# A change to a kernel

A Trainium2 kernel in raw Bass. Each change is traced through the code before it is run; then its result is given, and at the end why.

## The inputs

From the reference program:

~~~python
D_MODEL = 2048
BATCH = 1
SEQ = 256
DEPTH = 2
N_EVEN = (DEPTH + 1) // 2
N_ODD = DEPTH // 2
RMS_EPS = 1e-6
HG_HEADS = 8
HG_KDIM = 128
HG_VDIM = D_MODEL // 2 // HG_HEADS
HG_CHUNK = 64
HG_K_TOTAL = HG_HEADS * HG_KDIM
HG_V_TOTAL = HG_HEADS * HG_VDIM
SB_HEADS = 8
SB_HEAD_DIM = D_MODEL // 2 // SB_HEADS
SB_BLOCK = 128
SB_TOTAL = SB_HEADS * SB_HEAD_DIM
AB_SIZES = (HG_K_TOTAL, HG_K_TOTAL, HG_V_TOTAL, HG_V_TOTAL, SB_TOTAL, SB_TOTAL, SB_TOTAL)
AB_IN_DIM = sum(AB_SIZES)
AB_SPLITS = tuple(int(v) for v in np.cumsum(AB_SIZES)[:-1])
MIX_WIDTH = HG_V_TOTAL + SB_TOTAL
POOL_WINDOWS = (2, 4, 8, 16)
N_POOL_GROUPS = len(POOL_WINDOWS)
POOL_GROUP = D_MODEL // N_POOL_GROUPS
FFN_HIDDEN = -(-8 * D_MODEL // (3 * 256)) * 256
kernel_name = 'hgrn2_stickbreak_pool_hybrid'
_drawn_inputs = setup_inputs
def setup_inputs(seed: int = 0) -> dict:
    key = jax.random.key(seed)
    ks = jax.random.split(key, 14)
    f32 = jnp.float32
    nrm = lambda k, shape, fan_in: jax.random.normal(k, shape, f32) * (fan_in ** -0.5)
    return {
        'x': jax.random.normal(ks[0], (BATCH, SEQ, D_MODEL), f32),
        'mix_norm': 1.0 + 0.02 * jax.random.normal(ks[1], (DEPTH, D_MODEL), f32),
        'ffn_norm': 1.0 + 0.02 * jax.random.normal(ks[2], (DEPTH, D_MODEL), f32),
        'final_norm': 1.0 + 0.02 * jax.random.normal(ks[3], (D_MODEL,), f32),
        'ab_w_in': nrm(ks[4], (N_EVEN, D_MODEL, AB_IN_DIM), D_MODEL),
        'lb_logits': 0.1 * jax.random.normal(ks[5], (N_EVEN + 1, HG_K_TOTAL), f32),
        'hg_out_norm': 1.0 + 0.02 * jax.random.normal(ks[6], (N_EVEN, HG_VDIM), f32),
        'ab_w_out': nrm(ks[7], (N_EVEN, MIX_WIDTH, D_MODEL), MIX_WIDTH),
        'pool_w': nrm(ks[8], (N_ODD, N_POOL_GROUPS, POOL_GROUP, POOL_GROUP), POOL_GROUP),
        'pool_scale': 1.0 + 0.02 * jax.random.normal(ks[9], (N_ODD, D_MODEL), f32),
        'ffn_w_gate': nrm(ks[10], (DEPTH, D_MODEL, FFN_HIDDEN), D_MODEL),
        'ffn_w_up': nrm(ks[11], (DEPTH, D_MODEL, FFN_HIDDEN), D_MODEL),
        'ffn_w_down': nrm(ks[12], (DEPTH, FFN_HIDDEN, D_MODEL), FFN_HIDDEN),
    }
def setup_inputs(seed=0):
    import zlib
    import numpy as np
    out = dict(_drawn_inputs(seed))
    spreads = {}
    factors = {'mix_norm': 2.741,
     'ffn_norm': 3.272,
     'final_norm': 2.939,
     'lb_logits': 8.0,
     'hg_out_norm': 6.301,
     'pool_scale': 4.78}
    for name, (base, spread) in spreads.items():
        noise = np.random.default_rng([zlib.crc32(name.encode()), seed]).standard_normal(out[name].shape)
        drawn = base * np.exp(spread * noise) if base else spread * noise
        out[name] = __import__('jax').numpy.asarray(drawn.astype(out[name].dtype))
    for name, factor in factors.items():
        out[name] = (out[name] * factor).astype(out[name].dtype)
    return out
~~~

## The kernel

This version passes the check below. Parts that the changes do not touch are left out, as marked.

~~~python
from contextlib import ExitStack, contextmanager
import concourse.bass as bass
from concourse import mybir
F32 = mybir.dt.float32
F32R = mybir.dt.float32r
U32 = mybir.dt.uint32
ALU = mybir.AluOpType
ACT = mybir.ActivationFunctionType
AX = mybir.AxisListType
P = 128
TOKENS = 256
D = 2048
DT = D // P
FFN = 5632
HEADS = 8
PAIRS = HEADS // 2
EPS = 1e-6
RING = 4
COLS = 256
DEPTH = 8
SLOT = DEPTH * COLS
QA, FA, IA, GA, QB, KB, VB = (1024 * n for n in range(7))
UNITS = (4, 4, 3)
WIDE = 512
# ... lines 25 to 35 stand in the diff
FFN_SLOTS = 8 * UNIT_ALL + 4 * UNIT_ALL
FFN_JOBS = 2 * UNIT_ALL + 4 * len(UNITS)
# ... lines 38 to 47 left out
V_MIX, V_FFN, V_LB, V_HGN, V_ALL = 0, 32, 64, 80, 81
# ... lines 49 to 54 left out
class Count:
    def __init__(self, base, stride=0, i=0):
        self.base, self.stride, self.i = base, stride, i
    def __add__(self, k):
        return Count(self.base + k, self.stride, self.i)
    def times(self, k):
        return Count(self.base * k, self.stride * k, self.i)
    def lap(self):
        return Count(self.base // RING, self.stride // RING, self.i)
    @property
    def place(self):
        assert self.stride % RING == 0
        return self.base % RING
    @property
    def parity(self):
        assert self.stride % 2 == 0
        return self.base % 2
    @property
    def value(self):
        return self.base + self.i * self.stride if self.stride else self.base
def need(eng, semaphore, count):
    v = count.value if isinstance(count, Count) else count
    if not (isinstance(v, int) and v <= 0):
        eng.wait_ge(semaphore, v)
class Chain:
    def __init__(self, eng, sem):
        self.eng, self.sem, self.base, self.n, self.used = eng, sem, 0, 0, 0
    def link(self, ins):
        ins.then_inc(self.sem, 1)
        self.n += 1
    def settle(self):
        self.eng.wait_ge(self.sem, self.base + self.n)
# ... lines 87 to 102 left out
def trunk(nc, x, mix_norm, ffn_norm, final_norm, ab_w_in, lb_logits, hg_out_norm, ab_w_out,
          pool_w, pool_scale, w_gate, w_up, w_down, out):
    with ExitStack() as ctx:
        def sb(name, shape, dt=F32):
            return ctx.enter_context(nc.sbuf_tensor(name, shape, dt))
        def sem(name):
            return ctx.enter_context(nc.semaphore(name))
        def semaphores(name, n):
            return [sem(f"{name}{i}") for i in range(n)]
        raw = sb("raw", [P, RING, SLOT])
        hi = sb("hi", [P, RING, SLOT], F32R)
        lo = sb("lo", [P, RING, SLOT], F32R)
        xn = sb("xn", [P, 2, D])
        act = sb("act", [P, DT, 2, TOKENS], F32R)
        mid = sb("mid", [P, DT, 2, TOKENS], F32R)
        ident = sb("ident", [P, P])
        ones = sb("ones", [P, P])
        vecs = sb("vecs", [P, V_ALL])
        vrows = sb("vrows", [P, P])
        lbs = sb("lbs", [P, 2, HEADS])
        eps = sb("eps", [P, 1])
        norms = sb("norms", [P, 5, 2])
        rows = norms[:, N_MIX0, :]
        ssq = sb("ssq", [P, 2, 4])
        z_scale = sb("z_scale", [P, 2, 2])
        rstd = sb("rstd", [P, TOKENS])
# ... lines 129 to 131 left out
        lmask = sb("lmask", [P, LEVELS, 64])
        work = sb("work", [P, 5904])
# ... lines 134 to 139 stand in the diff
        att_own = work[:, 2048:2560].rearrange("p (g t) -> p g t", g=4)
        att_cross = work[:, 2560:2816].rearrange("p (h t) -> p h t", h=2)
        W2 = 386
        sg = work[:, 2816:2816 + 772]
        kp = work[:, 3588:3588 + 772]
# ... lines 145 to 153 stand in the diff
        zt = [sig, hid]
        window = work[:, 2048:3584].rearrange("p (g t) -> p g t", g=GROUPS)
# ... lines 156 to 158 left out
        aux = ctx.enter_context(nc.psum_tensor("aux", [P, 4, 512], F32))
        def start_bank(n):
# ... lines 161 to 167 stand in the diff
        hi_ready = sem("hi_ready")
# ... lines 169 to 171 left out
        vec_T = sem("vec_T")
        vecs_ready = sem("vecs_ready")
        lb_diff = sem("lb_diff")
# ... lines 175 to 181 stand in the diff
        q_sig = sem("q_sig")
# ... lines 183 to 187 left out
        lo_ready = sem("lo_ready")
        job_emptied = sem("job_emptied")
        row_rstd = sem("row_rstd")
        diag_ready = sem("diag_ready")
        rstd_bc = sem("rstd_bc")
        z_scale_made = sem("z_scale_made")
        divided = sem("divided")
        h_ready = sem("h_ready")
        sb_out = sem("sb_out")
        w_ready = sem("w_ready")
# ... lines 198 to 200 left out
        hg_o = sem("hg_o")
        hg_out = sem("hg_out")
        q_ready = sem("q_ready")
        g_ready = sem("g_ready")
        windows_made = sem("windows_made")
# ... lines 206 to 212 stand in the diff
        level_done = sem("level_done")
        diag_done = sem("diag_done")
        hg_pv = sem("hg_pv")
# ... lines 216 to 218 left out
        vec_loaded = sem("vec_loaded")
# ... lines 220 to 226 left out
        hid_made = sem("hid_made")
# ... lines 228 to 245 stand in the diff
                dst = raw[:, s.place, 0:size].rearrange("p (k c) -> p k c", k=depth)
# ... lines 247 to 264 stand in the diff
                        load(Count(s0 + 2 * m + i), wide_rows(ab_w_out[0], row + WIDE * i, WIDE * m), 4)
            sp.wait_ge(hg_out, PAIRS)
            sp.dma_start(across, pool_scale[0].partition_broadcast(P)).then_inc(scale_loaded, 16)
# ... lines 268 to 290 left out
        def _(pool):
# ... lines 292 to 328 left out
            tiles = ((0, 2 * P), (2 * P, P))
# ... lines 330 to 347 left out
        def _(sc):
            def copy(out_, in_):
                return nc.scalar.copy(out_, in_)
            def split(s):
                need(sc, raw_loaded[s.place], (s.lap() + 1).times(16))
                need(sc, slot_used, s + (1 - RING))
                copy(hi[:, s.place, :], raw[:, s.place, :]).then_inc(hi_ready, 1)
            def take_cross(s, job):
                need(sc, slot_used, s + 1)
                need(sc, job_emptied, job)
                copy(cross[:], bank(job)[:, :, TOKENS:]).then_inc(cross_ready, 1)
            def sigmoid(out_, in_, scale=1.0):
# ... lines 360 to 413 stand in the diff
                        sc.wait_ge(z_done, p + 1)
                        sigmoid(sg2[:, :, 0:P], aux[:, 1:3, 0:P], z_scale[:, 0, 0:1])
# ... lines 416 to 426 stand in the diff
                    need(sc, divided, p.times(3) + (PAIRS + 1))
                    sigmoid(k, k).then_inc(f_sig, 1)
# ... lines 429 to 437 stand in the diff
            def hg_last(p, j):
                if j == 0:
                    need(sc, level_done, p.times(LEVELS + 1) + (LEVELS + 1))
                    copy(att_cross, aux[:, 2, 0:2 * P].rearrange("p (h t) -> p h t", h=2)).then_inc(cross_att, 1)
# ... lines 442 to 445 left out
                if j == 2:
                    need(sc, hg_mean, p + 1)
                    root(suf, aux[:, 3, :].rearrange("p (h t) -> p h t", h=2), 1.0 / P).then_inc(hg_rms, 1)
                if j == 3:
                    need(sc, hg_o, p + 1)
# ... lines 451 to 457 stand in the diff
                    hg_last(Count(-1, 1, i), j)
            def take_hi(k, dst, gain):
                sc.wait_ge(turned, k + 1)
                if gain is None:
                    copy(dst, aux[:, 2:4, :].rearrange("p b (d t) -> p (b d) t", t=TOKENS)).then_inc(turn_hi, 1)
# ... lines 463 to 494 left out
            for layer, (s_ffn, j_ffn) in enumerate(((S_FFN0, J_FFN0), (S_FFN1, J_FFN1))):
# ... lines 496 to 506 left out
                for g, (s0, j0, u0, n) in enumerate(ffn_groups(s_ffn, j_ffn)):
# ... lines 508 to 528 left out
                    last = g == len(UNITS) - 1
# ... lines 530 to 547 left out
        def _(ve):
            V = nc.vector
            chain = Chain(ve, dve_chain)
            def mul(out_, a, b):
                return V.tensor_tensor(out_, a, b, ALU.mult)
            def split(s):
                need(ve, hi_ready, s + 1)
                V.tensor_tensor(lo[:, s.place, :], raw[:, s.place, :], hi[:, s.place, :].bitcast(F32),
                                ALU.subtract).then_inc(lo_ready, 1)
            def empty(out_, s, job, crosses):
                need(ve, cross_ready, crosses + 1)
                V.tensor_tensor(out_, bank(job)[:, :, 0:TOKENS], cross[:], ALU.add).then_inc(job_emptied, 1)
            def divide(a, job):
                need(ve, job_emptied, job + 1)
                mul(a, a, rstd2).then_inc(divided, 1)
            def add_residual(s, job, m):
# ... lines 564 to 585 stand in the diff
            V.reciprocal(rows, rows).then_inc(row_rstd, 1)
            ve.wait_ge(row_rstd, 1)
            for h in range(2):
                V.tensor_scalar(diag[:, h, :], ident[:], rows[:, h:h + 1], None, ALU.mult).then_inc(diag_ready, 1)
# ... lines 590 to 621 stand in the diff
                            chain.link(V.tensor_tensor(a, a, tri[:, 1:2, :].to_broadcast((P, 2, P)), ALU.max))
                            chain.link(V.tensor_tensor(b, b, tri[:, 0:1, :].to_broadcast((P, 2, P)), ALU.mult))
                        chain.settle()
                        chain.link(V.tensor_tensor_scan(cum[:, ::-1], kp[:, ::-1], reset[:, ::-1], 0.0,
# ... lines 626 to 633 stand in the diff
                h, n = 1 << lv, TOKENS >> lv
                X, Q, K, A, B = (halves(a, lv) for a in (xl[lv % 2], q, k, pre, suf))
# ... lines 636 to 639 left out
                mul(X[:, :, 1, :], Q[:, :, 1, :], A[:, :, 1, :]).then_inc(x_level, 1)
# ... lines 641 to 647 left out
            def keep_level(lv):
# ... lines 649 to 652 left out
                V.copy_predicated(o, m.bitcast(U32), d).then_inc(level_kept, 1)
            def hg_own(p, j):
                s, job = p.times(HG_SLOTS) + (S_HG + j), p.times(HG_JOBS) + (J_HG + j // 2)
# ... lines 656 to 663 stand in the diff
                    for c in range(2):
                        head = one(p.times(2) + c)
                        chain.link(V.tensor_scalar(pre[:, c, :], k[:, c, :], lbs[:, 1, head], lbs[:, 0, head],
                                                   ALU.mult, ALU.add))
# ... lines 668 to 676 stand in the diff
                    need(ve, q_ready, p + 1)
                elif j == 5:
                    need(ve, diag_done, p + 1)
                    chain.link(mul(att_own, aux[:, 3, :].rearrange("p (g t) -> p g t", g=4),
# ... lines 681 to 694 stand in the diff
                    mul(gate, gate, vT).then_inc(g_ready, 1)
# ... lines 696 to 708 left out
            def hg_last(p, j):
                if j == 0:
                    keep_level(LEVELS - 1)
                if j == 2:
# ... lines 713 to 718 left out
                    for c in range(2):
                        ins = V.scalar_tensor_tensor(xl[0][:, c, :], xl[0][:, c, :], vecs[:, V_HGN:V_HGN + 1],
# ... lines 721 to 723 left out
                    ins.then_inc(hg_o, 1)
                if j == 3:
                    need(ve, hg_hi, p + 1)
                    V.tensor_tensor(mid[:, tiles_of(p), 1, :], xl[0], mid[:, tiles_of(p), 0, :].bitcast(F32),
# ... lines 728 to 734 stand in the diff
                        need(ve, level_done, Count(LEVELS - (LEVELS + 1), LEVELS + 1, i))
# ... lines 736 to 738 left out
            def take_lo(k, dst, gain):
                ve.wait_ge(turn_hi, k + 1)
                if gain is None:
                    V.tensor_tensor(dst[:, :, 1, :], aux[:, 2:4, :].rearrange("p b (d t) -> p (b d) t", t=TOKENS),
                                    dst[:, :, 0, :].bitcast(F32), ALU.subtract).then_inc(turn_taken, 1)
                    return
                for d in range(4):
                    ins = V.scalar_tensor_tensor(dst[:, d, 1, :],
# ... lines 747 to 762 left out
            def gate_out(job, u, norm):
                for h in range(2):
                    ve.wait_ge(gate_sig, 2 * u + h + 1)
                    ins = V.scalar_tensor_tensor(hid[:, h, :], bank(job)[:, h, :], norms[:, norm, h:h + 1],
# ... lines 767 to 886 left out
        def _(pe):
            mm = nc.tensor.matmul
            def slot(s, job, rhs, k0, depth, first, last):
                if first:
                    need(pe, job_emptied, job + (-1))
                need(pe, lo_ready, s + 1)
                for c in range(2):
                    for n in range(depth):
                        at = n * COLS + c * P
                        mm(bank(job)[:, c, :], hi[:, s.place, at:at + P], rhs[:, k0 + n, :, :],
                           start=(first and n == 0), stop=False)
                        ins = mm(bank(job)[:, c, TOKENS:], lo[:, s.place, at:at + P], rhs[:, k0 + n, 0, :],
                                 start=False, stop=(last and n == depth - 1))
# ... lines 900 to 964 stand in the diff
                if lv == 1:
                    need(pe, cross_att, p)
                X = xl[lv % 2]
                for h in range(2):
# ... lines 969 to 971 left out
                    for n in range(2):
                        tile = X[:, h, n * P:(n + 1) * P]
                        upper = tile.rearrange("p (n two j) -> p n two j", two=2, j=1 << lv)[:, :, 1, :]
                        ins = mm(aux[:, 1 + lv % 2, (2 * h + n) * 64:(2 * h + n + 1) * 64], tile, upper,
                                 start=True, stop=True)
# ... lines 977 to 986 stand in the diff
                                     q[:, h, n * P:(n + 1) * P], start=True, stop=True)
                    ins.then_inc(diag_done, 1)
# ... lines 989 to 997 stand in the diff
                    level(p, 4)
                    level(p, 5)
            def hg_last(p, j):
                if j == 0:
                    level(p, 6)
                    level(p, 7)
# ... lines 1004 to 1012 stand in the diff
                    need(pe, hg_sq, p + 1)
                    mm(aux[:, 3, :], ones[:], xl[0].rearrange("p h t -> p (h t)"), start=True, stop=True
# ... lines 1015 to 1040 stand in the diff
                    for h in range(2):
                        at = (d % 2) * TOKENS + h * P
                        ins = turn(aux[:, 2 + d // 2, at:at + P], src[:, h, d * P:(d + 1) * P])
                ins.then_inc(turned, 1)
            def turn_hidden(layer, u, job):
                pe.wait_ge(job_emptied, job + 1)
# ... lines 1047 to 1049 left out
            def mix(g):
                if g == 0:
                    pe.wait_ge(windows_made, 2 * GROUPS)
                pe.wait_ge(job_emptied, J_POOL + g + 1)
# ... lines 1054 to 1125 left out
~~~

## The check

Each version is built for the chip and then run in the instruction-level simulator with its race detector on. The run must end, and the outputs must be finite and agree with the reference within bounds. A version can fail by a data race, a semaphore race, a deadlock, NaN or inf, wrong values, a read of memory that it has not written, or a refusal by the build. The simulator fills memory that was never written with NaN and refuses most reads of bytes that still belong to an earlier tile.

## Change 1, to the kernel above

~~~diff
--- before.py
+++ after.py
@@ -25,11 +25,13 @@
 WINDOWS = (2, 4, 8, 16)
 GROUPS = len(WINDOWS)
 SPILL = 16
-HG_LINKS = 29
+HG_LINKS = 30
 LEVELS = 7
-SB_SLOTS, SB_JOBS = 6, 3
+S_V, J_V = (0, 12), (0, 5)
+S_QK, J_QK = (4, 8, 16, 20), (1, 3, 6, 8)
 HG_SLOTS, HG_JOBS = 8, 4
-S_HG, J_HG = SB_SLOTS * PAIRS, SB_JOBS * PAIRS
+S_HG, J_HG = 24, 10
+X_HG = 2 * PAIRS
 S_OUTB, J_OUTB = S_HG + HG_SLOTS * PAIRS, J_HG + HG_JOBS * PAIRS
 S_OUTA, J_OUTA = S_OUTB + 8, J_OUTB + 4
 UNIT_ALL = sum(UNITS)
@@ -134,6 +136,7 @@
         def pair(a):
             return work[:, a:a + 512].rearrange("p (c t) -> p c t", c=2)
         q, k, vT = pair(0), pair(512), pair(1024)
+        values = work[:, 1024:2048].rearrange("p (h s v) -> p h s v", h=4, s=2)
         vnat = work[:, 1536:2048].rearrange("p (h s v) -> p h s v", h=2, s=2)
         att = work[:, 2048:2816].rearrange("p (h b t) -> p h b t", h=2, b=3)
         att_sb = work[:, 2048:2816].rearrange("p (h t) -> p h t", h=2)
@@ -145,9 +148,9 @@
         cum = work[:, 4360:4360 + 772]
         reset = work[:, 5132:5132 + 772]
         sg2, kp2, reset2 = (a.rearrange("p (h w) -> p h w", h=2) for a in (sg, kp, reset))
-        pre, suf, gate = pair(2816), pair(3328), pair(4864)
+        pre, suf, gate = pair(5376), pair(3328), pair(4864)
         xl = [pair(3840), pair(4352)]
-        diag = work[:, 1536:1792].rearrange("p (h t) -> p h t", h=2)
+        diag = work[:, 2048:2304].rearrange("p (h t) -> p h t", h=2)
         junk = mid[:, 0:4, :, :].rearrange("p a b t -> p (a b t)")
         sig = work[:, 0:1024].rearrange("p (h d) -> p h d", h=2)
         hid = work[:, 1024:2048].rearrange("p (h d) -> p h d", h=2)
@@ -161,7 +164,7 @@
             return (main if n < 4 else aux)[:, n % 4, :].rearrange("p (c t) -> p c t", c=2)
         def bank(job):
             return main[:, 2 * job.parity:2 * job.parity + 2, :]
-        x_loaded, raw_loaded = semaphores("x_loaded", 2), semaphores("raw_loaded", RING)
+        x_loaded, raw_loaded = semaphores("x_loaded", 4), semaphores("raw_loaded", RING)
         out_scaled = semaphores("out_scaled", 4)
         ident_made = sem("ident_made")
         pads_made = sem("pads_made")
@@ -175,7 +178,6 @@
         lb_ready = sem("lb_ready")
         h_hi = sem("h_hi")
         wt_ready = sem("wt_ready")
-        vnat_ready = sem("vnat_ready")
         sb_hi = sem("sb_hi")
         sb_sig = sem("sb_sig")
         f_sig = sem("f_sig")
@@ -206,7 +208,6 @@
         mix_done = sem("mix_done")
         slot_used = sem("slot_used")
         x_T = sem("x_T")
-        v_T = sem("v_T")
         w_T = sem("w_T")
         sb_pv = sem("sb_pv")
         z_done = sem("z_done")
@@ -228,18 +229,17 @@
         x_mixed = sem("x_mixed")
         scale_loaded = sem("scale_loaded")
         x_gained = sem("x_gained")
+        raw_first = sem("raw_first")
+        hi_first = sem("hi_first")
+        lo_first = sem("lo_first")
         final_loaded = sem("final_loaded")
         block = ctx.enter_context(nc.Block())
         @block.sync
         def _(sp):
-            rows_of = [(mix_norm.rearrange("l (t p) -> (l t) p", p=P), V_MIX, 32),
-                       (ffn_norm.rearrange("l (t p) -> (l t) p", p=P), V_FFN, 32),
-                       (lb_logits.rearrange("l (t p) -> (l t) p", p=P), V_LB, 16),
-                       (hg_out_norm, V_HGN, 1)]
-            for h in range(2):
-                sp.dma_start(xn[:, h, :], x[0, h * P:(h + 1) * P, :]).then_inc(x_loaded[h], 16)
-            for src, at, n in rows_of:
-                sp.dma_start(vrows[at:at + n, :], src).then_inc(vec_loaded, 16)
+            x_rows = x[0].rearrange("(h p) d -> p h d", p=P)
+            def load_x(c):
+                sp.dma_start(xn[:, :, WIDE * c:WIDE * (c + 1)], x_rows[:, :, WIDE * c:WIDE * (c + 1)]
+                             ).then_inc(x_loaded[c], 16)
             def load(s, src, depth):
                 need(sp, lo_ready, s + (1 - RING))
                 size = depth * src.shape[-1]
@@ -247,18 +247,32 @@
                 sp.dma_start(dst, src).then_inc(raw_loaded[s.place], 16)
             def block_rows(w, row, depth, col):
                 return w[row:row + depth * P, bass.ds(col, COLS)].rearrange("(k p) c -> p k c", p=P)
-            for p in range(PAIRS):
-                for n, part in enumerate((QB, KB, VB)):
-                    for half in range(2):
-                        load(Count(SB_SLOTS * p + 2 * n + half),
-                             block_rows(ab_w_in[0], 1024 * half, DEPTH, part + COLS * p), DEPTH)
+            def wide_rows(w, row, col, depth=4):
+                return w[row:row + depth * P, col:col + WIDE].rearrange("(k p) c -> p k c", p=P)
+            def first_half(a):
+                return raw[:, 0, 1024 * a:1024 * (a + 1)].rearrange("p (k c) -> p k c", k=2)
+            load_x(0)
+            sp.dma_start(first_half(0), wide_rows(ab_w_in[0], 0, VB, 2)).then_inc(raw_first, 16)
+            load_x(1)
+            sp.dma_start(first_half(1), wide_rows(ab_w_in[0], 2 * P, VB, 2)).then_inc(raw_loaded[0], 16)
+            load(Count(1), wide_rows(ab_w_in[0], WIDE, VB), 4)
+            for k in (2, 3):
+                load_x(k)
+                load(Count(k), wide_rows(ab_w_in[0], WIDE * k, VB), 4)
+            for v in range(2):
+                if v == 1:
+                    for k in range(4):
+                        load(Count(S_V[v] + k), wide_rows(ab_w_in[0], WIDE * k, VB + WIDE * v), 4)
+                for p in (2 * v, 2 * v + 1):
+                    for n, part in enumerate((QB, KB)):
+                        for half in range(2):
+                            load(Count(S_QK[p] + 2 * n + half),
+                                 block_rows(ab_w_in[0], 1024 * half, DEPTH, part + COLS * p), DEPTH)
             with sp.Fori(1, PAIRS + 1) as p:
                 for n, part in enumerate((FA, QA, IA, GA)):
                     for half in range(2):
                         load(Count(S_HG + 2 * n + half - HG_SLOTS, HG_SLOTS, p),
                              block_rows(ab_w_in[0], 1024 * half, DEPTH, p * COLS + (part - COLS)), DEPTH)
-            def wide_rows(w, row, col):
-                return w[row:row + WIDE, col:col + WIDE].rearrange("(k p) c -> p k c", p=P)
             for s0, row in ((S_OUTB, 1024), (S_OUTA, 0)):
                 for m in range(4):
                     for i in range(2):
@@ -360,54 +374,47 @@
                 return nc.scalar.activation(out_, in_, ACT.Sigmoid, scale=scale)
             def root(out_, in_, scale):
                 return nc.scalar.activation(out_, in_, ACT.Sqrt, bias=eps[:, 0:1], scale=scale)
+            for src, at, n in ((mix_norm.rearrange("l (t p) -> (l t) p", p=P), V_MIX, 32),
+                               (ffn_norm.rearrange("l (t p) -> (l t) p", p=P), V_FFN, 32),
+                               (lb_logits.rearrange("l (t p) -> (l t) p", p=P), V_LB, 16),
+                               (hg_out_norm, V_HGN, 1)):
+                sc.dma_start(vrows[at:at + n, :], src).then_inc(vec_loaded, 16)
             sc.wait_ge(vec_T, 1)
             copy(vecs[:], aux[:, 3, 0:V_ALL]).then_inc(vecs_ready, 1)
             sc.wait_ge(vecs_ready, 1)
-            for n in range(8):
-                sc.wait_ge(x_T, n + 1)
-                for c in range(2):
-                    ins = nc.scalar.mul(act[:, 2 * n + c, 0, :], start_bank(n)[:, c, :],
-                                        vecs[:, V_MIX + 2 * n + c:V_MIX + 2 * n + c + 1])
+            def h_hi_of(c):
+                sc.wait_ge(x_T, c + 1)
+                for d in range(4):
+                    ins = nc.scalar.mul(act[:, 4 * c + d, 0, :], start_bank(2 * c + d // 2)[:, d % 2, :],
+                                        vecs[:, V_MIX + 4 * c + d:V_MIX + 4 * c + d + 1])
                 ins.then_inc(h_hi, 1)
-                if n == 3:
-                    split(Count(0))
+            h_hi_of(0)
+            sc.wait_ge(raw_first, 16)
+            copy(hi[:, 0, 0:1024], raw[:, 0, 0:1024]).then_inc(hi_first, 1)
+            h_hi_of(1)
+            sc.wait_ge(raw_loaded[0], 16)
+            copy(hi[:, 0, 1024:], raw[:, 0, 1024:]).then_inc(hi_ready, 1)
             split(Count(1))
+            h_hi_of(2)
             split(Count(2))
+            h_hi_of(3)
+            split(Count(3))
             for h in range(2):
-                sc.wait_ge(x_loaded[h], 16)
-                if h:
+                if h == 0:
+                    for c in range(4):
+                        sc.wait_ge(x_loaded[c], 16)
+                else:
                     sc.wait_ge(row_sq, 1)
                 nc.scalar.activation(junk, xn[:, h, :], ACT.Square, accum_out=rows[:, h:h + 1]).then_inc(row_sq, 1)
-            split(Count(3))
             sc.wait_ge(ident_made, 1)
             sc.wait_ge(row_sq, 2)
             root(rows, rows, 1.0 / D).then_inc(row_rms, 1)
             sc.wait_ge(lb_diff, 1)
             sigmoid(lbs[:, 0, :], lbs[:, 1, :]).then_inc(lb_ready, 1)
-            def values():
-                v_of = aux[:, 0, :].rearrange("p (h s v) -> p h s v", h=2, s=2)
-                for n in range(2):
-                    ins = nc.scalar.mul(vnat[:, :, n, :], v_of[:, :, n, :], rows[:, n:n + 1])
-                ins.then_inc(vnat_ready, 1)
-            def sb_last(p, j):
-                if j == 0:
-                    sc.wait_ge(w_T, p + 1)
-                    copy(att_sb, aux[:, 1:3, 0:3 * P]).then_inc(wt_ready, 1)
-                    sc.wait_ge(v_T, p + 1)
-                    if p == 0:
-                        sc.wait_ge(row_rstd, 1)
-                    values()
-                if j == 1:
-                    sc.wait_ge(sb_pv, p + 1)
-                    copy(mid[:, 8 + 2 * p:10 + 2 * p, 0, :], aux[:, 3, :].rearrange("p (h t) -> p h t", h=2)
-                         ).then_inc(sb_hi, 1)
-            for p in range(PAIRS):
-                for j in range(SB_SLOTS):
-                    s, job = Count(SB_SLOTS * p + j), Count(SB_JOBS * p + j // 2)
-                    if j % 2:
-                        take_cross(s, job)
-                    split(s + RING)
-                    if j == 4:
+            def sb_after(s):
+                for p in range(PAIRS):
+                    done = S_QK[p] + 4
+                    if s == done:
                         if p == 0:
                             sc.wait_ge(pads_made, 1)
                             sc.wait_ge(z_scale_made, 2)
@@ -416,11 +423,27 @@
                         sigmoid(sg2[:, :, P + 1:W2 - 1], aux[:, 1:3, P:3 * P], z_scale[:, 0, 1:2])
                         sigmoid(kp2[:, :, 0:P], aux[:, 1:3, 0:P], z_scale[:, 1, 0:1])
                         sigmoid(kp2[:, :, P + 1:W2 - 1], aux[:, 1:3, P:3 * P], z_scale[:, 1, 1:2]).then_inc(sb_sig, 1)
-                    if p > 0:
-                        sb_last(p - 1, j)
+                    if s == done + 2:
+                        sc.wait_ge(w_T, p + 1)
+                        copy(att_sb, aux[:, 1:3, 0:3 * P]).then_inc(wt_ready, 1)
+                    if s == done + 3:
+                        sc.wait_ge(sb_pv, p + 1)
+                        copy(mid[:, 8 + 2 * p:10 + 2 * p, 0, :], aux[:, 3, :].rearrange("p (h t) -> p h t", h=2)
+                             ).then_inc(sb_hi, 1)
+            for v in range(2):
+                for c in range(4):
+                    split(Count(S_V[v] + c + RING))
+                    sb_after(S_V[v] + c)
+                for p in (2 * v, 2 * v + 1):
+                    for j in range(4):
+                        s = S_QK[p] + j
+                        if j % 2:
+                            take_cross(Count(s), Count(J_QK[p] + j // 2))
+                        split(Count(s + RING))
+                        sb_after(s)
             def hg_own(p, j):
                 s, job = p.times(HG_SLOTS) + (S_HG + j), p.times(HG_JOBS) + (J_HG + j // 2)
-                if j % 2:
+                if j in (1, 3, 7):
                     take_cross(s, job)
                 split(s + RING)
                 if j == 1:
@@ -429,9 +452,6 @@
                 if j == 3:
                     need(sc, divided, p.times(3) + (PAIRS + 2))
                     sigmoid(q, xl[1]).then_inc(q_sig, 1)
-                if j == 6:
-                    need(sc, v_T, p + (PAIRS + 1))
-                    values()
                 if j == 7:
                     need(sc, divided, p.times(3) + (PAIRS + 3))
                     sigmoid(vT, gate).then_inc(g_sig, 1)
@@ -451,7 +471,7 @@
                     copy(mid[:, tiles_of(p), 0, :], xl[0]).then_inc(hg_hi, 1)
             for j in range(HG_SLOTS):
                 hg_own(Count(0), j)
-                sb_last(PAIRS - 1, j)
+                sb_after(S_HG + j)
             with sc.Fori(1, PAIRS) as i:
                 for j in range(HG_SLOTS):
                     hg_own(Count(0, 1, i), j)
@@ -564,22 +584,28 @@
                 need(ve, slot_used, s + 1)
                 xs = xn[:, :, WIDE * m:WIDE * (m + 1)]
                 V.tensor_tensor(xs, xs, bank(job), ALU.add).then_inc(job_emptied, 1)
-            def h_lo(n):
-                ve.wait_ge(h_hi, n + 1)
-                for c in range(2):
-                    ins = V.scalar_tensor_tensor(act[:, 2 * n + c, 1, :], start_bank(n)[:, c, :],
-                                                 vecs[:, V_MIX + 2 * n + c:V_MIX + 2 * n + c + 1],
-                                                 act[:, 2 * n + c, 0, :].bitcast(F32), ALU.mult, ALU.subtract)
-                    if c == 0:
+            def h_lo(c):
+                ve.wait_ge(h_hi, c + 1)
+                for d in range(4):
+                    ins = V.scalar_tensor_tensor(act[:, 4 * c + d, 1, :], start_bank(2 * c + d // 2)[:, d % 2, :],
+                                                 vecs[:, V_MIX + 4 * c + d:V_MIX + 4 * c + d + 1],
+                                                 act[:, 4 * c + d, 0, :].bitcast(F32), ALU.mult, ALU.subtract)
+                    if d < 3:
                         chain.link(ins)
                 ins.then_inc(h_ready, 1)
-            for n in range(4):
-                h_lo(n)
-            split(Count(0))
-            for n in range(4, 8):
-                h_lo(n)
-            for n in range(1, 4):
-                split(Count(n))
+            h_lo(0)
+            ve.wait_ge(hi_first, 1)
+            V.tensor_tensor(lo[:, 0, 0:1024], raw[:, 0, 0:1024], hi[:, 0, 0:1024].bitcast(F32),
+                            ALU.subtract).then_inc(lo_first, 1)
+            h_lo(1)
+            ve.wait_ge(hi_ready, 1)
+            V.tensor_tensor(lo[:, 0, 1024:], raw[:, 0, 1024:], hi[:, 0, 1024:].bitcast(F32),
+                            ALU.subtract).then_inc(lo_ready, 1)
+            split(Count(1))
+            h_lo(2)
+            split(Count(2))
+            h_lo(3)
+            split(Count(3))
             V.tensor_tensor(lbs[:, 1, :], vecs[:, V_LB:V_LB + HEADS], vecs[:, V_LB + HEADS:V_LB + 2 * HEADS],
                             ALU.subtract).then_inc(lb_diff, 1)
             ve.wait_ge(row_rms, 1)
@@ -590,32 +616,10 @@
             for n, sign in enumerate((1.0, -1.0)):
                 V.tensor_scalar(z_scale[:, n, :], rows, sign * float(P) ** -0.5, None, ALU.mult
                                 ).then_inc(z_scale_made, 1)
-            def sb_last(p, j):
-                if j == 1:
-                    ve.wait_ge(sb_hi, p + 1)
-                    V.tensor_tensor(mid[:, 8 + 2 * p:10 + 2 * p, 1, :],
-                                    aux[:, 3, :].rearrange("p (h t) -> p h t", h=2),
-                                    mid[:, 8 + 2 * p:10 + 2 * p, 0, :].bitcast(F32), ALU.subtract).then_inc(sb_out, 1)
-            for p in range(PAIRS):
-                for j in range(SB_SLOTS):
-                    s, job = Count(SB_SLOTS * p + j), Count(SB_JOBS * p + j // 2)
-                    if j == 1:
-                        need(ve, z_done, p)
-                        empty(q, s, job, job)
-                    if j == 3:
-                        if p == 0:
-                            ve.wait_ge(rstd_bc, 1)
-                            chain.link(V.tensor_copy(rstd[:], aux[:, 3, 0:TOKENS]))
-                            ve.wait_ge(lb_ready, 1)
-                            chain.link(V.tensor_scalar(lbs[:, 1, :], lbs[:, 0, :], -1.0, 1.0, ALU.mult, ALU.add))
-                            chain.settle()
-                        empty(k, s, job, job)
-                        divide(k, job)
-                    if j == 5:
-                        need(ve, v_T, p)
-                        empty(vT, s, job, job)
-                    split(s + RING)
-                    if j == 4:
+            def sb_after(s):
+                for p in range(PAIRS):
+                    done = S_QK[p] + 4
+                    if s == done:
                         ve.wait_ge(sb_sig, p + 1)
                         for at in (0, P + 1 + P):
                             a, b = kp2[:, :, at:at + P], sg2[:, :, at:at + P]
@@ -626,8 +630,47 @@
                                                         ALU.mult, ALU.add))
                         chain.settle()
                         mul(sg[:, 0:2 * W2 - 1], sg[:, 0:2 * W2 - 1], cum[:, 1:2 * W2]).then_inc(w_ready, 1)
-                    if p > 0:
-                        sb_last(p - 1, j)
+                    if s == done + 3:
+                        ve.wait_ge(sb_hi, p + 1)
+                        V.tensor_tensor(mid[:, 8 + 2 * p:10 + 2 * p, 1, :],
+                                        aux[:, 3, :].rearrange("p (h t) -> p h t", h=2),
+                                        mid[:, 8 + 2 * p:10 + 2 * p, 0, :].bitcast(F32), ALU.subtract).then_inc(sb_out, 1)
+            def keep_values(dst, s, job, width):
+                need(ve, slot_used, s + 1)
+                for n in range(2):
+                    ins = V.tensor_scalar(dst[:, :, n, :],
+                                          bank(job)[:, n, 0:width].rearrange("p (h v) -> p h v", v=P),
+                                          rows[:, n:n + 1], None, ALU.mult)
+                    if n == 0:
+                        chain.link(ins)
+                ins.then_inc(job_emptied, 1)
+            for v in range(2):
+                for c in range(4):
+                    s = S_V[v] + c
+                    if c == 3:
+                        ve.wait_ge(row_rstd, 1)
+                        need(ve, sb_pv, 2 * v)
+                        keep_values(values, Count(s), Count(J_V[v]), WIDE)
+                    split(Count(s + RING))
+                    sb_after(s)
+                for p in (2 * v, 2 * v + 1):
+                    for j in range(4):
+                        s = S_QK[p] + j
+                        job, crosses = Count(J_QK[p] + j // 2), Count(2 * p + j // 2)
+                        if j == 1:
+                            need(ve, z_done, p)
+                            empty(q, Count(s), job, crosses)
+                        if j == 3:
+                            if p == 0:
+                                ve.wait_ge(rstd_bc, 1)
+                                chain.link(V.tensor_copy(rstd[:], aux[:, 3, 0:TOKENS]))
+                                ve.wait_ge(lb_ready, 1)
+                                chain.link(V.tensor_scalar(lbs[:, 1, :], lbs[:, 0, :], -1.0, 1.0, ALU.mult, ALU.add))
+                                chain.settle()
+                            empty(k, Count(s), job, crosses)
+                            divide(k, job)
+                        split(Count(s + RING))
+                        sb_after(s)
             def halves(a, lv):
                 return a.rearrange("p h (n two j) -> p (h n) two j", two=2, j=1 << lv)
             def level(p, lv):
@@ -656,8 +699,8 @@
                 if j == 1:
                     need(ve, diag_done, p)
                     if p.stride == 0:
-                        ve.wait_ge(w_T, PAIRS)
-                    empty(k, s, job, job)
+                        ve.wait_ge(z_done, PAIRS)
+                    empty(k, s, job, p.times(3) + X_HG)
                     divide(k, job)
                     split(s + RING)
                     need(ve, f_sig, p + 1)
@@ -668,9 +711,11 @@
                     chain.settle()
                     V.tensor_scalar(k, pre, -1.0, 1.0, ALU.mult, ALU.add).then_inc(f_ready, 1)
                 elif j == 3:
-                    empty(xl[1], s, job, job)
+                    empty(xl[1], s, job, p.times(3) + (X_HG + 1))
                     divide(xl[1], job)
                     split(s + RING)
+                    if p.stride == 0:
+                        ve.wait_ge(w_T, PAIRS)
                     chain.link(V.memset(suf, 1.0))
                     need(ve, q_sig, p + 1)
                     mul(q, q, xl[1]).then_inc(q_ready, 1)
@@ -681,14 +726,16 @@
                                    ident[:].unsqueeze(1).to_broadcast((P, 4, P))))
                     chain.settle()
                     level(p, 2)
-                    need(ve, v_T, p + PAIRS)
-                    empty(vT, s, job, job)
+                    if p.stride == 0:
+                        ve.wait_ge(sb_pv, PAIRS)
+                    need(ve, hg_pv, p)
+                    keep_values(vnat, s, job, COLS)
                     level(p, 3)
                     split(s + RING)
                 elif j == 7:
                     level(p, 6)
                     level(p, 7)
-                    empty(gate, s, job, job)
+                    empty(gate, s, job, p.times(3) + (X_HG + 2))
                     divide(gate, job)
                     split(s + RING)
                     need(ve, g_sig, p + 1)
@@ -728,7 +775,7 @@
                                     ALU.subtract).then_inc(hg_out, 1)
             for j in range(HG_SLOTS):
                 hg_own(Count(0), j)
-                sb_last(PAIRS - 1, j)
+                sb_after(S_HG + j)
             with chain.loop(1, PAIRS, HG_LINKS) as i:
                 for j in range(HG_SLOTS):
                     if j == 0:
@@ -900,65 +947,103 @@
                 ins.then_inc(slot_used, 1)
             def turn(out_, in_):
                 return nc.tensor.transpose(out_, in_, ident[:])
-            def turn_x(n, h):
-                for c in range(2):
-                    ins = turn(start_bank(n)[:, c, h * P:(h + 1) * P], xn[:, h, (2 * n + c) * P:(2 * n + c + 1) * P])
-                return ins
-            pe.wait_ge(ident_made, 1)
-            pe.wait_ge(x_loaded[0], 16)
-            for n in range(7):
-                turn_x(n, 0)
-            pe.wait_ge(vec_loaded, 4 * 16)
-            nc.tensor.transpose(aux[:, 3, 0:V_ALL], vrows[0:V_ALL, :], ident[0:V_ALL, 0:V_ALL]).then_inc(vec_T, 1)
-            pe.wait_ge(x_loaded[1], 16)
-            for n in range(7):
-                turn_x(n, 1).then_inc(x_T, 1)
-            pe.wait_ge(vecs_ready, 1)
-            turn_x(7, 0)
-            turn_x(7, 1).then_inc(x_T, 1)
-            def weigh(o, h, a00, a01, a11, **kw):
-                mm(o[:, 0:P], vnat[:, h, 0, :], a00, start=True, stop=False)
-                mm(o[:, P:2 * P], vnat[:, h, 0, :], a01, start=False, stop=False)
-                return mm(o[:, P:2 * P], vnat[:, h, 1, :], a11, start=False, stop=True)
-            def turn_v():
-                for h in range(2):
-                    for n in range(2):
-                        ins = turn(aux[:, 0, (2 * h + n) * P:(2 * h + n + 1) * P], vT[:, h, n * P:(n + 1) * P])
-                ins.then_inc(v_T, 1)
-            def sb_last(p, j):
-                if j == 0:
-                    pe.wait_ge(w_ready, p + 1)
+            def turn_x(c):
+                pe.wait_ge(x_loaded[c], 16)
+                for d in range(4):
                     for h in range(2):
-                        for n, at in enumerate((0, P + 1, 2 * P + 1)):
-                            ins = turn(aux[:, 1 + h, n * P:(n + 1) * P], sg2[:, h, at:at + P])
-                    ins.then_inc(w_T, 1)
-                    pe.wait_ge(job_emptied, SB_JOBS * p + 3)
-                    turn_v()
-                if j == 1:
-                    pe.wait_ge(wt_ready, p + 1)
-                    pe.wait_ge(vnat_ready, p + 1)
-                    need(pe, sb_out, p)
-                    for h in range(2):
-                        ins = weigh(aux[:, 3, h * TOKENS:(h + 1) * TOKENS], h, *(att[:, h, n, :] for n in range(3)))
-                    ins.then_inc(sb_pv, 1)
-            for p in range(PAIRS):
-                for j in range(SB_SLOTS):
-                    if p == 0 and j < 2:
-                        pe.wait_ge(h_ready, 4 * (j + 1))
-                    slot(Count(SB_SLOTS * p + j), Count(SB_JOBS * p + j // 2), act, DEPTH * (j % 2), DEPTH,
-                         j % 2 == 0, j % 2 == 1)
-                    if p == 0 and j == 2:
-                        pe.wait_ge(diag_ready, 2)
-                        mm(aux[:, 3, 0:TOKENS], ones[:], diag.rearrange("p h t -> p (h t)"), start=True, stop=True
-                           ).then_inc(rstd_bc, 1)
-                    if j == 4:
+                        ins = turn(start_bank(2 * c + d // 2)[:, d % 2, h * P:(h + 1) * P],
+                                   xn[:, h, (4 * c + d) * P:(4 * c + d + 1) * P])
+                ins.then_inc(x_T, 1)
+            def weigh(o, v0, v1, a00, a01, a11):
+                mm(o[:, 0:P], v0, a00, start=True, stop=False)
+                mm(o[:, P:2 * P], v0, a01, start=False, stop=False)
+                return mm(o[:, P:2 * P], v1, a11, start=False, stop=True)
+            def sb_after(s):
+                for p in range(PAIRS):
+                    done = S_QK[p] + 4
+                    if s == done:
                         pe.wait_ge(divided, p + 1)
                         for h in range(2):
                             mm(aux[:, 1 + h, 0:P], q[:, h, 0:P], k[:, h, 0:P], start=True, stop=True)
                             ins = mm(aux[:, 1 + h, P:3 * P], q[:, h, P:], k[:, h, :], start=True, stop=True)
                         ins.then_inc(z_done, 1)
-                    if p > 0:
-                        sb_last(p - 1, j)
+                    if s == done + 2:
+                        pe.wait_ge(w_ready, p + 1)
+                        for h in range(2):
+                            for n, at in enumerate((0, P + 1, 2 * P + 1)):
+                                ins = turn(aux[:, 1 + h, n * P:(n + 1) * P], sg2[:, h, at:at + P])
+                        ins.then_inc(w_T, 1)
+                    if s == done + 3:
+                        pe.wait_ge(wt_ready, p + 1)
+                        pe.wait_ge(job_emptied, J_V[p // 2] + 1)
+                        need(pe, sb_out, p)
+                        for h in range(2):
+                            v0, v1 = (values[:, 2 * (p % 2) + h, n, :] for n in range(2))
+                            ins = weigh(aux[:, 3, h * TOKENS:(h + 1) * TOKENS], v0, v1,
+                                        *(att[:, h, n, :] for n in range(3)))
+                        ins.then_inc(sb_pv, 1)
+            def wide(s, job, lhs, k0, first, last):
+                if first:
+                    need(pe, job_emptied, job - 1)
+                pe.wait_ge(lo_ready, s + 1)
+                wide_tiles(s, job, lhs, k0, first, last, range(4)).then_inc(slot_used, 1)
+            def wide_tiles(s, job, lhs, k0, first, last, tiles):
+                at = s % RING
+                for n in tiles:
+                    w_hi, w_lo = (a[:, at, n * WIDE:(n + 1) * WIDE] for a in (hi, lo))
+                    for h in range(2):
+                        o = bank(Count(job))[:, h, :]
+                        t_hi, t_lo = (lhs[:, k0 + n, c, h * P:(h + 1) * P] for c in range(2))
+                        mm(o, t_hi, w_hi, start=(first and n == 0), stop=False)
+                        mm(o, t_hi, w_lo, start=False, stop=False)
+                        ins = mm(o, t_lo, w_hi, start=False, stop=(last and n == 3))
+                return ins
+            def natural(s, job, k0, first, last):
+                if first:
+                    need(pe, job_emptied, job + (-1))
+                need(pe, lo_ready, s + 1)
+                for n in range(DEPTH):
+                    w_hi, w_lo = (a[:, s.place, n * COLS:(n + 1) * COLS] for a in (hi, lo))
+                    for h in range(2):
+                        o = bank(job)[:, h, 0:COLS]
+                        t_hi, t_lo = (act[:, k0 + n, c, h * P:(h + 1) * P] for c in range(2))
+                        mm(o, t_hi, w_hi, start=(first and n == 0), stop=False)
+                        mm(o, t_hi, w_lo, start=False, stop=False)
+                        ins = mm(o, t_lo, w_hi, start=False, stop=(last and n == DEPTH - 1))
+                ins.then_inc(slot_used, 1)
+            pe.wait_ge(ident_made, 1)
+            turn_x(0)
+            pe.wait_ge(vec_loaded, 4 * 16)
+            nc.tensor.transpose(aux[:, 3, 0:V_ALL], vrows[0:V_ALL, :], ident[0:V_ALL, 0:V_ALL]).then_inc(vec_T, 1)
+            turn_x(1)
+            for v in range(2):
+                for c in range(4):
+                    s = S_V[v] + c
+                    if s == 0:
+                        pe.wait_ge(h_ready, 1)
+                        pe.wait_ge(lo_first, 1)
+                        wide_tiles(0, 0, act, 0, True, False, (0, 1))
+                        pe.wait_ge(lo_ready, 1)
+                        wide_tiles(0, 0, act, 0, False, False, (2, 3)).then_inc(slot_used, 1)
+                    else:
+                        if v == 0:
+                            pe.wait_ge(h_ready, c + 1)
+                        wide(s, J_V[v], act, 4 * c, c == 0, c == 3)
+                    if s == 0:
+                        turn_x(2)
+                    if s == 1:
+                        pe.wait_ge(vecs_ready, 1)
+                        turn_x(3)
+                    sb_after(s)
+                for p in (2 * v, 2 * v + 1):
+                    for j in range(4):
+                        slot(Count(S_QK[p] + j), Count(J_QK[p] + j // 2), act, DEPTH * (j % 2), DEPTH,
+                             j % 2 == 0, j % 2 == 1)
+                        if p == 0 and j == 0:
+                            pe.wait_ge(diag_ready, 2)
+                            mm(aux[:, 3, 0:TOKENS], ones[:], diag.rearrange("p h t -> p (h t)"), start=True, stop=True
+                               ).then_inc(rstd_bc, 1)
+                        sb_after(S_QK[p] + j)
             def level(p, lv):
                 need(pe, x_level, p.times(LEVELS + 1) + (lv + 1))
                 need(pe, level_kept, p.times(LEVELS) + (lv - 1 if lv else 0))
@@ -977,10 +1062,15 @@
                 ins.then_inc(level_done, 1)
             def hg_own(p, j):
                 s, job = p.times(HG_SLOTS) + (S_HG + j), p.times(HG_JOBS) + (J_HG + j // 2)
-                slot(s, job, act, DEPTH * (j % 2), DEPTH, j % 2 == 0, j % 2 == 1)
+                if j in (4, 5):
+                    natural(s, job, DEPTH * (j % 2), j % 2 == 0, j % 2 == 1)
+                else:
+                    slot(s, job, act, DEPTH * (j % 2), DEPTH, j % 2 == 0, j % 2 == 1)
                 if j == 5:
                     need(pe, q_ready, p + 1)
                     need(pe, hg_rms, p)
+                    if p.stride == 0:
+                        pe.wait_ge(sb_out, PAIRS)
                     for h in range(2):
                         for n in range(2):
                             ins = mm(aux[:, 3, (2 * h + n) * P:(2 * h + n + 1) * P], k[:, h, n * P:(n + 1) * P],
@@ -989,9 +1079,6 @@
                     level(p, 0)
                     level(p, 1)
                 if j == 6:
-                    need(pe, job_emptied, p.times(HG_JOBS) + (J_HG + 3))
-                    need(pe, hg_o, p)
-                    turn_v()
                     level(p, 2)
                     level(p, 3)
                 if j == 7:
@@ -1004,9 +1091,10 @@
                 if j == 1:
                     need(pe, level_kept, p.times(LEVELS) + LEVELS)
                     need(pe, cross_att, p + 1)
-                    need(pe, vnat_ready, p + (PAIRS + 1))
+                    need(pe, job_emptied, p.times(HG_JOBS) + (J_HG + 3))
+                    need(pe, hg_o, p)
                     for h in range(2):
-                        ins = weigh(aux[:, 0, h * TOKENS:(h + 1) * TOKENS], h,
+                        ins = weigh(aux[:, 0, h * TOKENS:(h + 1) * TOKENS], vnat[:, h, 0, :], vnat[:, h, 1, :],
                                     att_own[:, 2 * h, :], att_cross[:, h, :], att_own[:, 2 * h + 1, :])
                     ins.then_inc(hg_pv, 1)
                 if j == 2:
@@ -1015,26 +1103,12 @@
                        ).then_inc(hg_mean, 1)
             for j in range(HG_SLOTS):
                 hg_own(Count(0), j)
-                sb_last(PAIRS - 1, j)
+                sb_after(S_HG + j)
             with pe.Fori(1, PAIRS) as i:
                 for j in range(HG_SLOTS):
                     hg_own(Count(0, 1, i), j)
                     hg_last(Count(-1, 1, i), j)
             pe.wait_ge(sb_out, PAIRS)
-            def wide(s, job, lhs, k0, first, last):
-                if first:
-                    need(pe, job_emptied, job - 1)
-                pe.wait_ge(lo_ready, s + 1)
-                at = s % RING
-                for n in range(4):
-                    w_hi, w_lo = (a[:, at, n * WIDE:(n + 1) * WIDE] for a in (hi, lo))
-                    for h in range(2):
-                        o = bank(Count(job))[:, h, :]
-                        t_hi, t_lo = (lhs[:, k0 + n, c, h * P:(h + 1) * P] for c in range(2))
-                        mm(o, t_hi, w_hi, start=(first and n == 0), stop=False)
-                        mm(o, t_hi, w_lo, start=False, stop=False)
-                        ins = mm(o, t_lo, w_hi, start=False, stop=(last and n == 3))
-                ins.then_inc(slot_used, 1)
             def turn_wide(k, src):
                 need(pe, turn_taken, k)
                 for d in range(4):
~~~

### Trace

1. Hunks in order.
- Constants: `HG_LINKS` 30. Slots V 0-3 and 12-15, QK 4-11 and 16-23, HG from 24. Jobs V 0 and 5, QK 1-4 and 6-9, HG from 10. `X_HG` 8.
- `work`: adds `values` at 1024:2048, moves `pre` to 5376:5888 and `diag` to 2048:2304.
- Semaphores: four `x_loaded`; `raw_first`, `hi_first`, `lo_first` in; `vnat_ready`, `v_T` out.
- SP: x by column chunks, slot 0 in two halves, V as wide rows.
- ACT: vector DMAs, new start order, `sb_after`, no `values()`, crosses only at j 1, 3, 7.
- DVE: new `h_lo`, split halves, `keep_values`, new cross counts, moved `w_T` wait, `sb_pv` wait.
- PE: `turn_x(c)`, `wide_tiles`, `natural`, no `turn_v`, an added `sb_out` wait.

2. Slot 0 halves. `first_half(0)` fills raw 0:1024, which is tiles 0 and 1 of 512 columns (rows 0-255). `first_half(1)` fills rows 256-511. ACT copies the first after `raw_first` 16 and the second after `raw_loaded[0]` 16. For slot 4, lap 1 gives a wait of 32, and `raw_loaded[0]` has had one earlier 16. Only the second half raises `hi_ready` and `lo_ready`, so slot numbering stays at 1. Reload of raw slot 0 waits for `lo_ready` 1, on the later DVE read; DVE is strict FIFO.

3. Start-up PSUM. Chunk c uses start banks 2c and 2c+1: main 0/1, main 2/3, aux 0/1, aux 2/3. Could job 0 overwrite transposes not yet read? It writes main 0/1 after `h_ready` 1, raised by the last of `h_lo(0)`, itself after `h_hi` 1. Job 1 (s=4) writes main 2/3 after PE has waited `h_ready` 4 at s=3. `turn_x(3)` overwrites the vector transpose in aux 3 only after `vecs_ready` 1.

4. Start-up deadlock? PE: chunks 0 and 1, then s=0 needs `h_ready` 1, `lo_first`, `lo_ready` 1. DVE raises `lo_ready` 1 after `h_lo(1)`, which needs x_T 2, already issued. s=1 needs `h_ready` 2 and `lo_ready` 2, which DVE reaches before `h_lo(2)`. s=2 needs `h_lo(2)` and `split(2)`, fed by `turn_x(2)` after s=0. s=3 needs x_T 4, issued after s=1. Every wait has an earlier source.

5. Accumulation at s=0. The first `wide_tiles` call starts at n=0 in both h banks; the second passes `first=False` and continues. c=3, n=3 stops. The operands `lhs[:, 4c+n, ...]` match weight rows 512c+128n.

6. Row statistics. ACT waits for all four x chunks before the h=0 square; h=1 follows through `row_sq`. `keep_values` reads `rows` after `row_rstd` 1, so the reciprocal has landed. `diag` now lies under `att_sb`: PE reads it at s=4, and the first `att_sb` write waits `w_T` 1, a later PE instruction (s=10). MATMULs complete in program order, as the Trainium skill's TensorE page states, so the read is over.

7. V job 0. DVE at c=3 waits `slot_used` 4 and reads bank[:, n, 0:512] as 4 heads of 128 into `values[:, :, n, :]`: 4·2·128 = 1024 words, ending at 2048. One PSUM input with a [P,1] scalar is legal. Job 2 (s=6) waits `job_emptied` 1 before reusing parity 0.

8. Pair 0: done = 8. z waits `divided` 1 from s=7. ACT then makes the sigmoids, DVE `w_ready` 1, PE turns at s=10, weighs at s=11 after `wt_ready` 1 and `job_emptied` 1. Next q is emptied at s=9 after `z_done` 1; k at s=11 comes later.

9. Pair 1 and V1: done = 12. At s=15 DVE stops on `sb_pv` 2 before overwriting `values`. Is that circular? The weigh needs `wt_ready` 2 (ACT s=14), `w_ready` 2 (DVE s=12), `sb_out` 1 (DVE s=11), and slot 15's `lo_ready` 16 came at DVE s=11. ACT `split(18)` needs raw slot 18, loadable at `lo_ready` 15 (DVE s=10). There is no cycle, and no overwrite of heads still being read.

10. Pairs 2 and 3: done = 20 and 24; the weighs at 23 and 27 wait `job_emptied` 6, which is job 5. Head index 2(p%2)+h gives 0-3. z for pair 3 falls at HG j=0, `w_T` at j=2, weigh at j=3; `sb_after(S_HG + j)` covers them.

11. HG p=0, j=1. k overwrites the operand of z; `ve.wait_ge(z_done, PAIRS)` covers it. `pre` 5376:5888 overlaps `reset` 5132:5904. Does pair 3's scan still need `reset`? It ran at s=24 on DVE with `chain.settle()` after it, and no later scan of that kind exists. `pre` no longer touches `sg`, so the absent `w_T` wait there is harmless. `gate` ends at 5376, where `pre` begins.

12. j=3. `suf` 3328:3840 overlaps `sg` to 3588, which PE transposes read; `ve.wait_ge(w_T, PAIRS)` stands directly before the memset. PE issues that turn at s=26 before slot 27, needing only `w_ready` 4 from DVE s=24. `xl[1]` overlaps `cum` and eight words of `kp`, whose last readers are earlier DVE instructions, covered by DVE's wait on its own `job_emptied` in `divide(k, job)` at j=1.

13. j=3 order. ACT waits `divided` 6, writes q, then waits `sb_pv` 4. DVE waits `q_sig`, then `sb_hi` 4. PE's weigh needs `wt_ready` 4 from ACT s=26 and `sb_out` 3 from DVE s=23. It proceeds.

14. j=5. `natural` writes 256 columns in each h bank. DVE waits `sb_pv` 4, `hg_pv` p and `slot_used` 30 before filling `vnat`. aux 3 takes the diagonal only after `sb_out` 4. `att_own` is written after `diag_done`, later on PE than the weigh reading `att`.

15. Counters. `cross_ready` has 2 per SB pair = 8, then 3 per HG pair: the waits 9, 10, 11 match `p.times(3)+X_HG` plus 0, 1, 2, with `empty` adding 1. `divided` has 4, then 5, 6, 7. Each job is emptied once. For i=2, `hg_last` has p=1 and waits `job_emptied` 17, that is job 16. The last pair's V is job 24, count 25; base 4·3+13 = 25.

16. Chain. The loop body gains one `chain.link` in `keep_values` (n==0) and loses none; 29+1 = 30. The j=5 stride is 8 slots and 4 jobs, so `place` and `parity` hold.

17. Removed waits. `turn_v` held `hg_o` against overwriting aux 0; the HG weigh now has `need(pe, hg_o, p)`. `vnat` is protected by `job_emptied` (J_HG+3) for the read and `hg_pv` for the rewrite. vT is written by ACT only at j=7 after `divided` 7, later than DVE's `sb_pv` wait.

18. Later users. `wide_rows` with default depth 4 equals the old 512 rows; `wide` keeps its arguments. The dependants of `J_OUTB`, Pool's scratch and any later `empty` call are left out.

19. Weighing. No printed line yields a race, deadlock or wrong value. The riskiest access is the `suf` memset over `sg`, closed by the moved `w_T` wait; next the `values` rewrite, closed by `need(ve, sb_pv, 2 * v)`. The forecast is that the version passes.

Verdict before the run: it passes the check (chance of passing: 82 in 100).

### Result

The version passed the check. It also gave the right result on a Trainium2 chip.

## Why change 1 passed

A near version failed with a data race:

~~~text
PsumBankConflict: PSUM bank conflict (core 0): PE WRITE(aux) and the earlier Activation READ(aux) both use PSUM bank 7, partitions 0-31, and nothing orders them: the earlier instruction is Activation instruction #94 and engine PE is only synchronized with Activation instructions through #93.
Prior Instruction I-1056 : ACT TensorCopy wait:S[sb_pv]>=4 out=[dt.float32r@mid_set+7168:[[8192, 128], [512, 2], [1, 256]]] in=[dt.float32@aux_set+1536:[[2048, 128], [1, 512]]]  update:S[sb_hi]++1
[cut]
~~~

From that version to this one:

~~~diff
--- before.py
+++ after.py
@@ -1070,4 +1070,6 @@
                     need(pe, q_ready, p + 1)
                     need(pe, hg_rms, p)
+                    if p.stride == 0:
+                        pe.wait_ge(sb_out, PAIRS)
                     for h in range(2):
                         for n in range(2):
~~~

The weakest place is the reuse of `aux[:, 3, :]`, PSUM bank 7 (`main` holds four banks). At HG j=3, ACT first issues `sigmoid(q, xl[1])` and only then, in `sb_after(S_HG + j)` with s=27, the copy of `aux[:, 3, :]` that waits `sb_pv` 4. DVE raises `q_ready` after `q_sig`, so `need(pe, q_ready, p + 1)` at j=5 orders PE behind the sigmoid but not behind the copy.

The near version had only that wait; `need(pe, hg_rms, p)` at p=0 emits nothing. Its message names that pair: a PE write to `aux`, and Activation #94 with `wait:S[sb_pv]>=4`, with PE synchronized only through #93, which is likely that sigmoid.

`pe.wait_ge(sb_out, PAIRS)` closes it. DVE raises `sb_out` 4 on the subtract that waits `sb_hi` 4, so both readers of the bank are done before the diagonal matmuls.

The kernel before the change made the last copy at j=1, before `q_sig` at j=3, so `q_ready` covered the ACT read there. The rule, from the message and from the Trainium skill's PSUM page: two engines on one bank and quadrant must be ordered, reads included.

The trace in hindsight. The forecast was right. Step 14 decided it: "aux 3 takes the diagonal only after `sb_out` 4". It did not say that `q_ready` stops short of the copy, and step 19 named the `suf` memset as riskiest instead, though the near run broke at aux 3.

Recounted: the last SB weigh falls at 24+3=27, `keep_values` waits `slot_used` 30, the last V job is 24 with count 25, and the cross counts start at 8.

Step 16's total of 30 links rests partly on left-out lines; the added link and some of the others are printed. Step 18 leaves later users open. The pass settles both for the simulator, and the right result on the chip agrees.

To carry over. When a reader of a PSUM bank moves to a later step of a software pipeline, check that the next writer's semaphore wait is raised after that reader, and not by an earlier instruction of the reader's engine.
